# A change to a kernel

A Trainium2 kernel in raw Bass. Each change is traced through the code before it is run; then its result is given, and at the end why.

## The inputs

From the reference program:

~~~python
D_MODEL = 1024
BATCH = 1
SEQ = 2048
DEPTH = 2
DEC_BATCH = 8
DEC_SEQ = 1
PAST_LEN = 16384
PAGE_SIZE = 128
MIX_WIDTH = D_MODEL
GLA_WIDTH = MIX_WIDTH // 2
RET_WIDTH = MIX_WIDTH - GLA_WIDTH
GLA_HEADS = 4
GLA_DV = GLA_WIDTH // GLA_HEADS
GLA_DK = GLA_DV // 2
GLA_RANK = 16
GLA_GATE_TAU = 16.0
RET_HEADS = 4
RET_DV = RET_WIDTH // RET_HEADS
RET_DK = RET_DV // 2
IN_COLS = (2 * GLA_HEADS * GLA_DK + 2 * GLA_WIDTH + GLA_RANK
           + 2 * RET_HEADS * RET_DK + 2 * RET_WIDTH)
CHUNK = 64
ROPE_BASE = 10000.0
EPS = 1e-6
GN_EPS = 1e-5
kernel_name = 'hymba_gla_retnet_hybrid_step'
F32 = jnp.float32
_drawn_inputs = setup_inputs
def setup_inputs(seed: int = 0) -> dict:
    key = jax.random.key(seed)
    ks = jax.random.split(key, 14)
    nrm = jax.random.normal
    return {
        'x_prompt': nrm(ks[0], (BATCH, SEQ, D_MODEL), F32),
        'x_sample': nrm(ks[1], (DEC_BATCH, DEC_SEQ, D_MODEL), F32),
        'state_gla': nrm(ks[2], (DEPTH, DEC_BATCH, GLA_HEADS, GLA_DK, GLA_DV), F32),
        'state_ret': nrm(ks[3], (DEPTH, DEC_BATCH, RET_HEADS, RET_DK, RET_DV), F32),
        'norm_w': 1.0 + 0.05 * nrm(ks[4], (DEPTH, D_MODEL), F32),
        'w_in': nrm(ks[5], (DEPTH, D_MODEL, IN_COLS), F32) * D_MODEL ** -0.5,
        'gla_w2': nrm(ks[6], (DEPTH, GLA_RANK, GLA_HEADS * GLA_DK), F32) * GLA_RANK ** -0.5,
        'gla_b': 0.1 * nrm(ks[7], (DEPTH, GLA_HEADS * GLA_DK), F32),
        'gla_norm_w': 1.0 + 0.05 * nrm(ks[8], (DEPTH, GLA_DV), F32),
        'ret_norm_w': 1.0 + 0.05 * nrm(ks[9], (DEPTH, RET_WIDTH), F32),
        'ret_norm_b': 0.02 * nrm(ks[10], (DEPTH, RET_WIDTH), F32),
        'w_out': nrm(ks[11], (DEPTH, MIX_WIDTH, D_MODEL), F32) * MIX_WIDTH ** -0.5,
        'final_norm_w': 1.0 + 0.05 * nrm(ks[12], (D_MODEL,), F32),
    }
def setup_inputs(seed=0):
    import zlib
    import numpy as np
    out = dict(_drawn_inputs(seed))
    spreads = {}
    factors = {'ret_norm_b': 5.104}
    for name, (base, spread) in spreads.items():
        noise = np.random.default_rng([zlib.crc32(name.encode()), seed]).standard_normal(out[name].shape)
        drawn = base * np.exp(spread * noise) if base else spread * noise
        out[name] = __import__('jax').numpy.asarray(drawn.astype(out[name].dtype))
    for name, factor in factors.items():
        out[name] = (out[name] * factor).astype(out[name].dtype)
    return out
~~~

## The kernel

This version passes the check below. Parts that the changes do not touch are left out, as marked.

~~~python
import itertools
from contextlib import ExitStack
import numpy as np
import concourse.bass as bass
from concourse import mybir
D, SEQ, DEPTH, DECB, PAST = 1024, 2048, 2, 8, 16384
HEADS, DK, DV, RANK = 4, 64, 128, 16
EPS, GN_EPS, TAU, ROPE_BASE = 1e-6, 1e-5, 16.0, 10000.0
TOK = 128
BLK = 512
TPB = BLK // TOK
NBLK = SEQ // BLK
KT = D // 128
GATE = KT * RANK
# ... lines 15 to 19 left out
HALVES = 2 * (SLOTS - 1)
# ... lines 21 to 25 left out
V_X0, V_X1, V_MS, V_NV, V_LAST = 26, 27, 31, 32, 34
MID = TOK // 2 - 1
class Count:
    def __init__(self, sem, per, base=0):
        self.sem, self.per, self.base = sem, per, base
    def at(self, n, k):
        return n * self.per + (self.base + k)
def build(nc, d):
# ... lines 34 to 36 left out
    with ctx:
# ... lines 38 to 44 left out
        xn = sb("xn", [128, TPB, D])
        h_hi = sb("h_hi", [128, KT, BLK], f32r)
        h_lo = sb("h_lo", [128, KT, BLK], f32r)
        m_hi = sb("m_hi", [128, KT, BLK], f32r)
        m_lo = sb("m_lo", [128, KT, BLK], f32r)
# ... lines 50 to 56 left out
        k_t = region[:, 8192:9216].rearrange("p (i n) -> p i n", i=2)
        rope = sb("rope", [128, 2, BLK])
        ex = sb("ex", [128, 2, 2, BLK])
        fin_w = ex[:, 0, :, :].rearrange("p a n -> p (a n)")
        em = sb("em", [128, TPB, 2, 2])
        cc = sb("cc", [128, 2, TPB])
        spare = sb("spare", [128, 32])
# ... lines 64 to 70 stand in the diff
        s_ret = sb("s_ret", [128, 256])
        s_gla = sb("s_gla", [128, 256])
        s_mid = sb("s_mid", [128, 256])
        bns = sb("bns", [128, 2, HEADS, 6])
        agg = sb("agg", [128, 2, HEADS, 2])
        msq = sb("msq", [128, 2, HEADS])
# ... lines 77 to 86 left out
        gmask = sb("gmask", [128, TOK], u8)
        rmask = sb("rmask", [128, HEADS * TOK])
        kdec = sb("kdec", [128, HEADS])
        qdec = sb("qdec", [128, 2, TOK])
        small = sb("small", [128, 16])
        half = sb("half", [128, 24])
        nw = sb("nw", [128, KT])
        par = sb("par", [128, 17])
        parh = sb("parh", [128, 9])
        w2b = sb("w2b", [128, 256])
        wg = sb("wg", [128, KT, 32])
        bias_row = sb("bias_row", [128, 1])
# ... lines 99 to 107 left out
        hs = sb("hs", [128, KT, 32])
        ms = sb("ms", [128, KT, 32])
# ... lines 110 to 121 left out
        bank = [ctx.enter_context(nc.psum_tensor(f"bank{i}", [128, 512], f32)) for i in range(8)]
        P, ATT, OB, ST, X = bank[0:4], bank[4], bank[5], bank[6], bank[7]
        SC = (ATT[:, 0:256], OB[:, 0:256])
        OUT = (ATT[:, 256:512], OB[:, 256:512])
# ... lines 126 to 134 left out
        gate_x, cum_b = Count(sem("gate_x"), 2), Count(sem("cum_b"), 2)
# ... lines 136 to 138 left out
        lr_sb, gate_l, ex_sb, em_sb, ex_one = Count(sem("lr_sb"), 1), Count(sem("gate_l"), 6), Count(sem("ex_sb"), 4), Count(sem("em_sb"), 2), Count(sem("ex_one"), 2)
        k_raw, v_sb, g_tanh, o_sb = Count(sem("k_raw"), 2), Count(sem("v_sb"), 8), Count(sem("g_tanh"), 8), Count(sem("o_sb"), 8)
        m_aff, mhi_sb, hhi_sb, h_sb = Count(sem("m_aff"), 4), Count(sem("mhi_sb"), 8), Count(sem("hhi_sb"), 8), Count(sem("h_sb"), 8)
        la_sb, q_raw, rope_st, qk_gla = Count(sem("la_sb"), 2), Count(sem("q_raw"), 2), Count(sem("rope_st"), 16), Count(sem("qk_gla"), 4)
# ... lines 143 to 149 left out
        s_v = Count(sem("s_v"), V_LAST, base=V_LAST - V_X1)
# ... lines 151 to 156 left out
        columns = itertools.cycle(range(30))
# ... lines 158 to 169 left out
        def in_decode(h):
            kind, j = h // HALVES % NBLK, h % HALVES // 2 + 1
            return kind == 0 and j <= 24 or kind == 1 and j > 24
        def load_half(act, h):
# ... lines 174 to 180 left out
            elif h >= STAGES:
# ... lines 182 to 185 left out
        def split_hi(act, h):
# ... lines 187 to 191 left out
            c = slice(512 * (h % 2), 512 * (h % 2) + 512)
            nc.scalar.activation(w_hi[:, h // 2 % RING, c], stage(h), ACT.Copy).then_inc(hi_done, 1)
        def split_lo(pool, h):
# ... lines 195 to 197 left out
            r, c = h // 2 % RING, slice(512 * (h % 2), 512 * (h % 2) + 512)
            pool.tensor_tensor(w_lo[:, r, c], stage(h), w_hi[:, r, c].bitcast(f32), ALU.subtract).then_inc(lo_done, 1)
# ... lines 200 to 207 left out
        def tile_stats(vec, buf, t, halves=(0, 1)):
# ... lines 209 to 221 left out
        def next_stats(vec, m, first=False):
            if not first:
                vec.wait_ge(x_in.sem, x_in.at(m, 64))
            for t in range(TPB):
                if first:
                    vec.wait_ge(x_first[t], 16)
                i = tile_stats(vec, xn, t)
            i.then_inc(xstat.sem, 1)
            mean_square(vec, xstat, m)
        def next_norm(vec, m):
            vec.wait_ge(rstd_x.sem, rstd_x.at(m, 1))
            for t in range(TPB):
                i = vec.tensor_scalar(xn[:, t, :], xn[:, t, :], xrs[:, t:t + 1], None, ALU.mult)
            i.then_inc(xn_sb.sem, 1)
        def next_hi(act, m, k):
# ... lines 237 to 239 left out
            h4 = xn[:, :, 128 * k:128 * k + 128]
            nc.scalar.activation(h4, (X if k % 2 == 0 else ATT)[:, :].rearrange("p (t n) -> p t n", t=TPB), ACT.Copy, scale=nw[:, k:k + 1]).then_inc(h_sb.sem, 1)
            act.wait_ge(h_sb.sem, h_sb.at(m, k + 1))
            nc.scalar.activation(h_hi[:, k, :].rearrange("p (t n) -> p t n", t=TPB), h4, ACT.Copy).then_inc(hhi_sb.sem, 1)
        def next_lo(vec, m, k):
            vec.wait_ge(hhi_sb.sem, hhi_sb.at(m, k + 1))
            p4 = [a[:, k, :].rearrange("p (t n) -> p t n", t=TPB) for a in (h_lo, h_hi)]
            vec.tensor_tensor(p4[0], xn[:, :, 128 * k:128 * k + 128], p4[1].bitcast(f32), ALU.subtract).then_inc(hlo_sb.sem, 1)
        def next_transpose(pe, m, k):
            if k == 0:
                pe.wait_ge(xn_sb.sem, xn_sb.at(m, 1))
            dst = X if k % 2 == 0 else ATT
            if k >= 2:
                pe.wait_ge(h_sb.sem, h_sb.at(m, k - 1))
            for t in range(TPB):
                i = pe.transpose(dst[:, TOK * t:TOK * t + TOK], xn[:, t, 128 * k:128 * k + 128], ident[:, :])
# ... lines 256 to 258 left out
        def _(sp):
            def window(n, w):
                sp.wait_ge(slot_used, n * SLOTS + (w + RING))
            def load_next(m, t):
# ... lines 263 to 265 left out
                c = m % NBLK * BLK + t * TOK
                sp.dma_start(xn[:, t, :], src[c:c + TOK, :]).then_inc(x_in.sem if m > 0 else x_first[t], 16)
            def load_nw(m):
                sp.dma_start(nw[:, :], d["nw_all"][m, :, :]).then_inc(nw_in.sem, 16)
            def store_out(n, t):
                l, b = n // NBLK, n % NBLK
                rows = slice(b * BLK + t * TOK, b * BLK + t * TOK + TOK)
# ... lines 273 to 281 left out
            def load_par(l):
                sp.dma_start(par[:, :], d["par"][l, :, :]).then_inc(par_in, 16)
                sp.dma_start(w2b[:, :], d["w2b"][l, :, :]).then_inc(par_in, 16)
                sp.dma_start(wg[:, :, :], d["wg"][l, :, :, :]).then_inc(par_in, 16)
# ... lines 286 to 303 left out
            for dst, name in ((ident, "ident"), (xs, "x_sample"), (cum, "cum"), (rmask, "rmask"), (kdec, "kdec"), (qdec, "qdec"),
                              (small, "small"), (gsum, "gsum"), (fin4, "fin4"), (bias_row, "bias_row")):
                sp.dma_start(dst[:], d[name]).then_inc(const_in, 16)
            load_par(0)
            for n in range(DEPTH * NBLK):
# ... lines 309 to 312 left out
                for w in range(20):
# ... lines 314 to 324 left out
                    if b == 1:
# ... lines 326 to 331 left out
                        if w == 9:
                            sp.wait_ge(s_v.sem, s_v.at(l, V_SS[0]))
# ... lines 334 to 338 left out
                        if w == 19:
                            sp.wait_ge(s_v.sem, s_v.at(l, V_SS[1]))
# ... lines 341 to 343 left out
                if b == NBLK - 1 and l < DEPTH - 1:
                    sp.wait_ge(gate_x.sem, gate_x.at(n, 2))
                    sp.wait_ge(s_v.sem, s_v.at(l, V_LAST))
# ... lines 347 to 349 left out
                if b == 1:
                    sp.wait_ge(s_v.sem, s_v.at(l, V_SS[1]))
                for t in range(TPB):
                    window(n, 25 + t)
                    sp.dma_start(y_t[:, t, :], src[b * BLK + t * TOK:b * BLK + t * TOK + TOK, :]).then_inc(res_in.sem, 16)
# ... lines 355 to 364 left out
                if n == (DEPTH - 1) * NBLK + 2:
                    sp.wait_ge(s_v.sem, s_v.at(l, V_LAST))
# ... lines 367 to 376 left out
        def _(pool):
# ... lines 378 to 382 left out
            for c, (s, credit) in enumerate(((slot_used, RING), (stored.sem, 16), (y_add.sem, 8), (st_saved, 32))):
                pool.memset(tmp[:, 0, c:c + 1], 0.0).then_inc(s, credit)
            pool.wait_ge(sets, 5)
            def rsqrt(dst, src, s):
                pool.tensor_tensor(dst, src, half[0:dst.shape[0], 0:dst.shape[-1]], ALU.pow).then_inc(s, 1)
            def final_weight(n, i):
                b, t, c = n % NBLK, 2 + i // 2, slice(512 * (i % 2), 512 * (i % 2) + 512)
# ... lines 390 to 394 left out
            pool.wait_ge(s_v.sem, s_v.at(0, V_NV - V_LAST))
# ... lines 396 to 398 left out
            for l in range(DEPTH):
                def body(l, n, kind):
                    for w in range(SLOTS):
# ... lines 402 to 406 left out
                        if w == 16 and n % NBLK == 2:
                            pool.wait_ge(s_v.sem, s_v.at(l, V_NV))
# ... lines 409 to 417 left out
                        if w in (15, 20) and kind == 1:
                            pool.wait_ge(s_v.sem, s_v.at(l, V_SV[w // 20]))
                            rsqrt(ors[:, :], ovar[:, :], s_p.sem)
                        if 15 <= w < 19:
# ... lines 422 to 424 left out
                                pool.tensor_tensor(m_lo[:, g:g + 4, TOK * t:TOK * t + TOK], tmp[:, t % 2, :].rearrange("p (h n) -> p h n", h=4),
                                                   m_hi[:, g:g + 4, TOK * t:TOK * t + TOK].bitcast(f32), ALU.subtract).then_inc(mlo_sb.sem, 1)
# ... lines 427 to 433 left out
        def _(pe):
            pe.wait_ge(const_in, 160)
            def sample_sum(l):
                pe.wait_ge(s_v.sem, s_v.at(l, V_MS - V_LAST))
                if l > 0:
                    pe.wait_ge(o_sb.sem, o_sb.at((l - 1) * NBLK + 2, 4))
                pe.matmul((ATT if l > 0 else ST)[:, 0:2], gsum[:, :], sms[:, :], start=True, stop=True).then_inc(xsum_ps.sem, 1)
            sample_sum(0)
            for k in range(KT):
                next_transpose(pe, 0, k)
            for l in range(DEPTH):
                def body(l, n, kind):
                    def hT_slot0():
                        pe.wait_ge(hlo_sb.sem, hlo_sb.at(n, 8))
                        if n == 0:
                            sample_transposed(l)
# ... lines 450 to 457 stand in the diff
                            for k in range(KT):
                                i = pe.matmul(X[0:32, 128:136], wg[:, k, :], hs[:, k, 0:8], start=(k == 0), stop=(k == KT - 1))
                            i.then_inc(lrs_ps.sem, 1)
                    def sample_transposed(l):
                        pe.wait_ge(s_v.sem, s_v.at(l, 0))
                        for c in range(2):
                            i = pe.transpose(ST[:, 128 * c:128 * c + 128], xsn[:, 128 * c:128 * c + 128], ident[:, :])
                        i.then_inc(xs_t.sem, 1)
                    def unit_slot(u, s):
# ... lines 467 to 470 left out
                        for q in range(4):
# ... lines 472 to 475 left out
                            for kk in range(2):
# ... lines 477 to 480 left out
                                if natural:
                                    cols = slice(512 * kk, 512 * kk + 512)
                                    tile = slice(TOK * q, TOK * q + TOK)
                                    prods = [(a_hi[:, k, tile], w_hi[:, r, cols]), (a_hi[:, k, tile], w_lo[:, r, cols]), (a_lo[:, k, tile], w_hi[:, r, cols])]
                                else:
                                    cols = slice(512 * kk + 128 * q, 512 * kk + 128 * q + 128)
# ... lines 487 to 492 left out
                        if kind == 0 and u < 6:
# ... lines 494 to 499 left out
                        if kind == 1 and u >= 6:
                            if u == 6 and s == 0:
                                pe.wait_ge(s_v.sem, s_v.at(l, V_MIX))
                                pe.wait_ge(o_sb.sem, o_sb.at(n, 8))
                            if u == 7 and s == 0:
                                pe.wait_ge(s_v.sem, s_v.at(l, V_X0))
                            for kk in range(2):
                                k = (2 * s + kk + 4) % 8
                                for c in range(4):
                                    i = pe.matmul(OB[32 * c:32 * c + 32, 0:128], ms[:, k, :], stage(first + kk)[:, 128 * c:128 * c + 128],
                                                  start=(s == 0 and kk == 0), stop=(s == 3 and kk == 1))
                        i.then_inc(slot_used, 1)
                    def free_sample_bank(u):
                        if u == 1:
                            pe.wait_ge(z_sb.sem, z_sb.at(l, 1))
                        elif u == 2:
                            pe.wait_ge(kn_sb.sem, kn_sb.at(n, 2))
                        elif u == 3:
                            pe.wait_ge(sret_sb.sem, sret_sb.at(n, 4))
                        elif u == 4:
                            pe.wait_ge(z_sb.sem, z_sb.at(l, 4))
                        elif u == 5:
                            pe.wait_ge(kn_sb.sem, kn_sb.at(n, 4))
                    def z_transposed(dst, u):
                        pe.wait_ge(z_sb.sem, z_sb.at(l, u + 1))
                        pe.transpose(dst, z_u, ident[:, :]).then_inc(zt_ps.sem, 1)
                    def sample_outputs(g):
# ... lines 527 to 530 left out
                        pe.wait_ge(s_v.sem, s_v.at(l, V_SS[g]))
# ... lines 532 to 536 left out
                    def sample_outputs_t(g):
                        pe.wait_ge(s_v.sem, s_v.at(l, V_SN[g]))
                        pe.wait_ge(kn_sb.sem, kn_sb.at(n, 4)) if g else pe.wait_ge(o_sb.sem, o_sb.at(n, 4))
                        for c in range(4):
                            i = pe.transpose((ATT, X)[g][:, 128 * c:128 * c + 128], o_d[:, 128 * c:128 * c + 128], ident[:, :])
                        i.then_inc(ot_ps.sem, 1)
                    def sample_work(w):
                        if kind == 0:
                            if w == 2:
                                pe.wait_ge(lrs_sb.sem, lrs_sb.at(l, 1))
                                for q in range(2):
                                    i = pe.matmul(X[:, 144 + 8 * q:152 + 8 * q], w2b[0:32, 128 * q:128 * q + 128], lr_s[:, :], start=True, stop=True)
# ... lines 549 to 551 left out
                            if w == 13:
                                pe.wait_ge(o_sb.sem, o_sb.at(n, 4))
                                z_transposed(ATT[:, 0:128], 2)
                            if w == 17:
                                pe.wait_ge(zt_sb.sem, zt_sb.at(l, 2))
                                z_transposed(ATT[:, 0:128], 3)
                            if w == 25:
                                pe.wait_ge(o_sb.sem, o_sb.at(n, 8))
                                z_transposed(ATT[:, 0:128], 5)
                        if kind == 1:
# ... lines 562 to 570 left out
                    def free_bank(u, q):
                        if u == 0:
                            pe.wait_ge(y_add.sem, n * 8 + (4 + q + 1))
                        elif u == 1:
                            pe.wait_ge(q_raw.sem, q_raw.at(n, q + 1)) if q < 2 else pe.wait_ge(k_raw.sem, k_raw.at(n, q - 1))
                        elif u == 2:
                            pe.wait_ge(v_sb.sem, v_sb.at(n, q + 1))
                        elif u == 3:
                            pe.wait_ge(g_silu.sem, g_silu.at(n, q + 1))
                        elif u == 4:
                            pe.wait_ge(qk_gla.sem, qk_gla.at(n, q + 1))
                        elif u == 5:
                            pe.wait_ge(v_sb.sem, v_sb.at(n, 4 + q + 1))
                        elif u == 6:
# ... lines 585 to 587 left out
                    def keys_natural(g):
                        if g == 0:
                            pe.wait_ge(rope_st.sem, rope_st.at(n, 8))
                            pe.wait_ge(em_sb.sem, em_sb.at(n, 1))
                            if kind == 0:
                                pe.wait_ge(zt_sb.sem, zt_sb.at(l, 1))
                        else:
# ... lines 595 to 597 left out
                            if kind == 0:
                                pe.wait_ge(zt_sb.sem, zt_sb.at(l, 3))
                            if kind == 1:
                                pe.wait_ge(s_v.sem, s_v.at(l, V_SO[0]))
                        for t in range(TPB):
                            for p in range(2):
                                c = 256 * (t % 2) + 128 * p
                                i = pe.transpose((X, ATT)[t // 2][:, c:c + 128], k_t[:, p, TOK * t:TOK * t + TOK], ident[:, :])
                            if t % 2 == 1:
                                i.then_inc(kn_ps.sem, 1)
                    def scores(g, t):
                        tile = slice(TOK * t, TOK * t + TOK)
# ... lines 610 to 616 left out
                        for p in range(2):
                            for hh in range(2):
                                r = slice(64 * hh, 64 * hh + 64)
                                i = pe.matmul(SC[hh][:, 128 * p:128 * p + 128], k_t[r, p, tile], q_t[r, p, tile], start=True, stop=True)
                        i.then_inc(att_ps.sem, 1)
                    def outputs(g, t):
                        tile = slice(TOK * t, TOK * t + TOK)
# ... lines 624 to 626 left out
                        if t == 0 and kind == 0:
# ... lines 628 to 635 left out
                        for p in range(2):
                            for hh in range(2):
                                h, c = 2 * p + hh, slice(128 * p, 128 * p + 128)
                                pe.matmul(OUT[hh][:, c], a[:, h, :], v_n[:, t, 128 * h:128 * h + 128], start=(p == 0), stop=False, skip_group_check=True)
                        for p in range(2):
                            for hh in range(2):
                                r, c = slice(64 * hh, 64 * hh + 64), slice(128 * p, 128 * p + 128)
                                i = pe.matmul(OUT[hh][:, c], q_t[r, p, tile], s[r, c], start=False, stop=(p == 1), skip_group_check=True)
                        i.then_inc(o_ps.sem, 1)
                    def state_update(g, t):
                        if g == 1 and t == 0 and kind == 1:
                            pe.wait_ge(od_sb.sem, od_sb.at(l, 2))
                        for p in range(2):
                            for hh in range(2):
                                h, r = 2 * p + hh, slice(64 * hh, 64 * hh + 64)
                                i = pe.matmul(ST[r, 128 * p:128 * p + 128], k_n[:, t, 64 * h:64 * h + 64], v_n[:, t, 128 * h:128 * h + 128], start=True, stop=True)
                        i.then_inc(st_ps.sem, 1)
                    def mixed_t(g, t):
                        pe.wait_ge(normed.sem, normed.at(n, 4 * g + t + 1))
                        dst = X if g == 0 or t % 2 == 0 else ST
                        if g == 0:
                            pe.wait_ge(kn_sb.sem, kn_sb.at(n, 2)) if t == 0 else pe.wait_ge(m_aff.sem, m_aff.at(n, t))
                            if kind == 0:
                                pe.wait_ge(z_sb.sem, z_sb.at(l, 3))
                            if kind == 1:
                                pe.wait_ge(od_sb.sem, od_sb.at(l, 1))
                        elif t < 2:
                            pe.wait_ge(kn_sb.sem, kn_sb.at(n, 4))
                            pe.wait_ge(sgla_sb.sem, sgla_sb.at(n, 8))
                            if kind == 0:
                                pe.wait_ge(z_sb.sem, z_sb.at(l, 6))
                            if kind == 1:
                                pe.wait_ge(s_v.sem, s_v.at(l, V_SO[1]))
                        else:
                            pe.wait_ge(mix_sb.sem, mix_sb.at(n, 4 + t - 1))
                        for h in range(HEADS):
                            i = pe.transpose(dst[:, 128 * h:128 * h + 128], o_n[:, t, 128 * h:128 * h + 128], ident[:, :])
                        i.then_inc(mt_ps.sem, 1)
                    hT_slot0()
                    sample_work(0)
                    for w in range(1, SLOTS):
                        u, s = (w - 1) // 4, (w - 1) % 4
                        if u == 6 and s == 0:
# ... lines 679 to 693 stand in the diff
                                for t in range(TPB):
                                    i = pe.matmul(dst[:, TOK * t:TOK * t + TOK], la[:, t, 128 * p:128 * p + 128], cum[:, :], start=True, stop=True)
                                i.then_inc(cum_b.sem, 1)
                        if w in (7, 19):
                            keys_natural(w // 19)
                        for g, first in ((0, 8), (1, 20)):
# ... lines 700 to 711 left out
                        if 27 <= w < 31:
                            for k in (2 * (w - 27), 2 * (w - 27) + 1):
                                if k == 0:
                                    pe.wait_ge(mix_sb.sem, mix_sb.at(n, 7))
                                if k == 1:
                                    pe.wait_ge(att_sb.sem, att_sb.at(n, 8))
                                    if kind == 0:
# ... lines 719 to 726 left out
        def _(act):
# ... lines 728 to 738 left out
            for k in range(KT):
                next_hi(act, 0, k)
            for l in range(DEPTH):
                def body(l, n, kind):
                    def z_out(w):
# ... lines 744 to 746 left out
                        elif u == 4:
                            act.wait_ge(v_out, l * 32 + 16)
                        act.wait_ge(slot_used, n * SLOTS + (w + RING))
                        dst = z_v if u in (1, 4) else z_u
                        nc.scalar.activation(dst, (ST if Z_BANK[u] == "S" else X)[:, 0:128], ACT.Copy).then_inc(z_sb.sem, 1)
                    def sample_work(w):
                        if kind == 1 and w in (12, 18):
# ... lines 754 to 756 left out
                        if kind != 0:
                            return
                        if w == 2:
                            act.wait_ge(lrs_ps.sem, lrs_ps.at(l, 1))
                            nc.scalar.activation(lr_s[0:RANK, :], X[0:RANK, 128:136], ACT.Copy).then_inc(lrs_sb.sem, 1)
                        if w == 3:
# ... lines 763 to 767 left out
                            nc.scalar.activation(gt[:, :], gt[:, :], ACT.Ln, bias=1.0).then_inc(gl_s.sem, 1)
                        if w in (7, 14, 18, 26):
                            c = (7, 14, 18, 26).index(w)
                            act.wait_ge(zt_ps.sem, zt_ps.at(l, c + 1))
                            nc.scalar.activation(z_t[:, 4 * c:4 * c + 4, :], (X[:, 256:384] if c == 0 else ATT[:, 0:128]).rearrange("p (a b) -> p a b", b=32)[:, :, 0:8],
                                                 ACT.Copy).then_inc(zt_sb.sem, 1)
                        if w == 7:
                            act.wait_ge(s_v.sem, s_v.at(l, V_LA))
                            nc.scalar.activation(al[:, :], al[:, :], ACT.Exp, scale=1.0 / TAU).then_inc(al_s.sem, 1)
                        if w == 27:
                            act.wait_ge(zt_sb.sem, zt_sb.at(l, 4))
                            for g in range(2):
                                nc.scalar.activation(sg_s[:, 32 * g:32 * g + 32].rearrange("p (a b) -> p a b", b=8), z_t[:, 4 + 8 * g:8 + 8 * g, :],
                                                     ACT.Tanh, scale=0.5).then_inc(tg_s.sem, 1)
                    for w in range(SLOTS):
# ... lines 783 to 789 stand in the diff
                            for q in range(2):
                                wait_bank(act, n, 0, 2 + q)
                                nc.scalar.activation(k_t[:, q, :], P[2 + q][:, :], ACT.Copy).then_inc(k_raw.sem, 1)
                        if w in (9, 21):
                            g = w // 21
                            if g == 0 and n <= NBLK * (DEPTH - 1):
# ... lines 796 to 805 left out
                                nc.scalar.activation(g_t[:, q, :], P[q][:, :], ACT.Tanh, scale=0.5).then_inc(g_tanh.sem, 1)
                        if kind == 0 and w in Z_READ:
                            z_out(w)
                        for h in (2 * (w + AHEAD - 1), 2 * (w + AHEAD - 1) + 1) if w > 0 else ():
                            split_hi(act, n * HALVES + h)
                            load_half(act, n * HALVES + h + 2)
# ... lines 812 to 818 stand in the diff
                                act.wait_ge(gate_l.sem, gate_l.at(n, 3 * hf + 2))
                                nc.scalar.activation(tmp[:, hf, :], tmp[:, hf, :], ACT.Ln, bias=1.0).then_inc(gate_l.sem, 1)
                        if w == 6:
                            for p, src in ((0, ATT), (1, OB)):
                                act.wait_ge(cum_b.sem, cum_b.at(n, p + 1))
                                if p == 0 and n > NBLK * (DEPTH - 1):
# ... lines 825 to 827 left out
                                nc.scalar.activation(em[:, :, p, 0], src[:, MID:BLK:TOK], ACT.Exp).then_inc(em_sb.sem, 1)
                            for p in range(2):
                                act.wait_ge(ex_sb.sem, ex_sb.at(n, 2 * p + 2))
                                nc.scalar.activation(ex[:, p, :, MID:BLK:TOK], half[:, 0:2 * TPB].rearrange("p (a b) -> p a b", a=2), ACT.Exp, scale=0.0).then_inc(ex_one.sem, 1)
# ... lines 832 to 843 left out
                        if 14 <= w < 18:
# ... lines 845 to 848 left out
                            for h in range(HEADS):
                                i = nc.scalar.activation(tmp[:, t % 2, 128 * h:128 * h + 128], X[:, 128 * h:128 * h + 128], ACT.Identity,
                                                         scale=parh[:, 1 + h:2 + h], bias=parh[:, 5 + h:6 + h])
                            i.then_inc(m_aff.sem, 1)
                        if 15 <= w < 19:
                            t = w - 15
                            act.wait_ge(mix_sb.sem, mix_sb.at(n, t + 1))
                            nc.scalar.activation(m_hi[:, 4:8, TOK * t:TOK * t + TOK], tmp[:, t % 2, :].rearrange("p (h n) -> p h n", h=4), ACT.Copy).then_inc(mhi_sb.sem, 1)
# ... lines 857 to 862 left out
        def _(vec):
# ... lines 864 to 866 left out
            def step(i):
                i.then_inc(s_v.sem, 1)
            def sample_stats(l):
                step(vec.bn_stats(sbn[:, :], xs[:, :]))
                vec.wait_ge(s_v.sem, s_v.at(l, V_X1 + 1 - V_LAST))
                apart()
                step(vec.bn_aggr(sagg[:, :], sbn[:, :]))
                vec.wait_ge(s_v.sem, s_v.at(l, V_X1 + 2 - V_LAST))
                step(vec.tensor_tensor(smsq[:, :], sagg[:, 0:1], sagg[:, 0:1], ALU.mult))
                vec.wait_ge(s_v.sem, s_v.at(l, V_X1 + 3 - V_LAST))
                step(vec.tensor_tensor(sms[:, 0:1], smsq[:, :], sagg[:, 1:2], ALU.add))
            def sample_mean(l):
                vec.wait_ge(xsum_ps.sem, xsum_ps.at(l, 1))
                step(vec.tensor_scalar(svar[:, :], (ATT if l > 0 else ST)[:, 0:1], EPS, None, ALU.add))
            def sample_norm(l):
# ... lines 882 to 885 left out
                else:
                    vec.wait_ge(s_v.sem, s_v.at(l, -1))
                    step(vec.tensor_tensor(xsn[:, :], xsn[:, :], fin4[:, :], ALU.mult))
            vec.tensor_scalar(gmask[:, :], rmask[:, 0:TOK], 0.0, None, ALU.is_gt)
            for a in (hs, ms):
                vec.tensor_copy(a[:, :, 8:32], spare[:, 31:32].unsqueeze(2).to_broadcast([128, KT, 24]))
# ... lines 892 to 896 left out
            for k in range(KT):
                next_lo(vec, 0, k)
            for l in range(DEPTH):
                def body(l, n, kind):
                    def done(k):
                        vec.wait_ge(s_v.sem, s_v.at(l, k))
# ... lines 903 to 912 left out
                    def sample_gate():
                        vec.wait_ge(gl_s.sem, gl_s.at(l, 3))
                        step(vec.scalar_tensor_tensor(al[:, :], X[:, 144:160], 0.0, gt[:, :], ALU.min, ALU.subtract))
                    def sample_q_ret():
# ... lines 917 to 926 left out
                        for hh in range(2):
                            r = slice(64 * hh, 64 * hh + 64)
                            vec.tensor_copy(q_s[r, 0, :, :, hh], rot[r, 0:2, :])
                        step(vec.tensor_copy(k_s[:, 0, :, :], rot[:, 2:4, :]))
                    def sample_q_gla():
                        vec.wait_ge(zt_sb.sem, zt_sb.at(l, 3))
                        for hh in range(2):
                            r = slice(64 * hh, 64 * hh + 64)
# ... lines 935 to 975 left out
                    def sample_normed(g):
                        vec.wait_ge(s_p.sem, s_p.at(l, g + 1))
                        for c in range(4):
                            oc = o_d[:, 128 * c:128 * c + 128]
                            if g == 0:
                                i = vec.tensor_scalar(oc, oc, oagg[:, c, 0:1], ors[:, c:c + 1], ALU.subtract, ALU.mult)
# ... lines 982 to 984 left out
                    def sample_affine(g):
                        vec.wait_ge(ot_ps.sem, ot_ps.at(l, g + 1))
                        src = (ATT, X)[g][:, :].rearrange("p (i a j r) -> p i a j r", i=2, a=2, j=4)
                        dst = o_s[:, 32 * g:32 * g + 32].rearrange("p (i h a j) -> p i h a j", i=2, h=2, a=2)
                        for i in range(2):
                            for hh in range(2):
                                h = 2 * i + hh
                                if g == 0:
                                    x = vec.tensor_scalar(dst[:, i, hh, :, :], src[:, i, :, :, hh], parh[:, 1 + h:2 + h], parh[:, 5 + h:6 + h], ALU.mult, ALU.add)
                                else:
                                    x = vec.tensor_scalar(dst[:, i, hh, :, :], src[:, i, :, :, hh], parh[:, 0:1], None, ALU.mult)
                        step(x)
                    def sample_mixed():
# ... lines 998 to 1003 left out
                        for g in range(2):
                            c = slice(32 * g, 32 * g + 32)
                            i = vec.tensor_tensor(ms[:, 4 - 4 * g:8 - 4 * g, 0:8], o_s[:, c].rearrange("p (a b) -> p a b", b=8), sg_s[:, c].rearrange("p (a b) -> p a b", b=8), ALU.mult)
                        step(i)
                    def sample_residual(u):
                        vec.wait_ge(slot_used, n * SLOTS + (4 * (6 + u) + 5 + RING))
                        c = slice(128 * u, 128 * u + 128)
                        step(vec.tensor_tensor(xs[:, c], OB[:, 0:128], xs[:, c], ALU.add))
                    def sample_work(w):
                        if kind == 0:
# ... lines 1014 to 1019 left out
                        if kind == 1:
# ... lines 1021 to 1042 left out
                        if n % NBLK == 2:
                            if w == 8:
                                done(V_X1)
# ... lines 1046 to 1048 left out
                    def keys(g):
                        for hf, src in ((0, X), (1, ATT)):
                            vec.wait_ge(kn_ps.sem, kn_ps.at(n, 2 * g + hf + 1))
                            dst = k_n[:, 2 * hf:2 * hf + 2, :]
                            if g == 0:
                                vec.tensor_tensor(dst.rearrange("p t (h n) -> p t h n", h=HEADS), src[:, :].rearrange("p (t h n) -> p t h n", t=2, h=HEADS),
                                                  kdec[:, :].unsqueeze(1).unsqueeze(3).to_broadcast([128, 2, HEADS, DK]), ALU.mult).then_inc(kn_sb.sem, 1)
                            else:
                                vec.tensor_copy(dst, src[:, :].rearrange("p (t n) -> p t n", t=2)).then_inc(kn_sb.sem, 1)
                    def scores(g, t):
# ... lines 1059 to 1061 left out
                        for hh in range(2):
# ... lines 1063 to 1066 left out
                            else:
                                i = vec.copy_predicated(a_gla[:, :, :].rearrange("p (i h) n -> p i h n", h=2)[:, :, hh, :],
                                                        gmask[:, :].unsqueeze(1).to_broadcast([128, 2, TOK]), a3)
                        i.then_inc(att_sb.sem, 1)
                    def state(g, t):
                        vec.wait_ge(st_ps.sem, st_ps.at(n, 4 * g + t + 1))
                        if g == 0:
                            if t > 0:
                                vec.wait_ge(sret_sb.sem, sret_sb.at(n, t))
                            for p in range(2):
                                c = slice(128 * p, 128 * p + 128)
# ... lines 1078 to 1083 left out
                        for p in range(2):
                            c = slice(128 * p, 128 * p + 128)
# ... lines 1086 to 1108 left out
                    def norm(g, t):
                        z = t % 2
                        vec.wait_ge(rstd_o.sem, rstd_o.at(n, 4 * g + t + 1))
                        for h in range(HEADS):
                            oh = o_n[:, t, 128 * h:128 * h + 128]
                            if g == 0:
                                i = vec.tensor_scalar(oh, oh, agg[:, z, h, 0:1], rstd[:, z, h:h + 1], ALU.subtract, ALU.mult)
# ... lines 1116 to 1122 left out
                    def mixed(g, t):
                        gate = g_t[:, :, TOK * t:TOK * t + TOK]
                        dst = tmp[:, t % 2, :].rearrange("p (h n) -> p h n", h=HEADS)
                        if g == 0:
# ... lines 1127 to 1129 left out
                            vec.tensor_tensor(dst, dst, gate, ALU.mult).then_inc(mix_sb.sem, 1)
                        else:
# ... lines 1132 to 1136 left out
                            vec.scalar_tensor_tensor(dst, src, parh[:, 0:1], gate, ALU.mult, ALU.mult).then_inc(mix_sb.sem, 1)
                            tile = slice(TOK * t, TOK * t + TOK)
                            vec.wait_ge(mix_sb.sem, mix_sb.at(n, 4 + t + 1))
                            vec.tensor_copy(m_hi[:, 0:4, tile], dst).then_inc(mhi_sb.sem, 1)
                            vec.wait_ge(mhi_sb.sem, mhi_sb.at(n, 4 + t + 1))
                            vec.tensor_tensor(m_lo[:, 0:4, tile], dst, m_hi[:, 0:4, tile].bitcast(f32), ALU.subtract).then_inc(mlo_sb.sem, 1)
                    def rotate():
                        for p in range(2):
# ... lines 1145 to 1147 left out
                            elif p == 0:
                                vec.wait_ge(yn_sb.sem, yn_sb.at((n - 1) % NBLK, 2))
                            q4 = [a.rearrange("p (t n) -> p t n", t=TPB) for a in (q_t[:, p, :], P[p][:, :])]
                            vec.tensor_tensor(q4[0], q4[1], qdec[:, p, :].unsqueeze(1).to_broadcast([128, TPB, TOK]), ALU.mult).then_inc(q_raw.sem, 1)
                        vec.wait_ge(rope_in.sem, rope_in.at(n, 16))
                        vec.wait_ge(la_sb.sem, la_sb.at(n, 2))
                        c = 0
                        for i_ in (2, 3, 0, 1):
                            buf = q_t[:, i_, :] if i_ < 2 else k_t[:, i_ - 2, :]
# ... lines 1157 to 1170 left out
                            c += 4
                    if n == 0:
                        sample_start(l)
                    for w in range(1, SLOTS):
                        if kind == 0 and w == 2:
                            clear_states()
# ... lines 1177 to 1184 stand in the diff
                            vec.wait_ge(ex_one.sem, ex_one.at(n, 2))
                            vec.wait_ge(em_sb.sem, em_sb.at(n, 2))
                            for p in range(2):
                                i = vec.tensor_tensor(cc[:, p, 0:TPB - 1], ex[:, p, 0, TOK - 1:BLK - TOK:TOK], em[:, 1:TPB, p, 0], ALU.mult)
                            i.then_inc(cc_sb.sem, 1)
                            for p in range(2):
                                c = slice(128 * p, 128 * p + 128)
# ... lines 1192 to 1195 left out
                        if w == 17:
# ... lines 1197 to 1199 left out
                            for p in range(2):
                                wait_bank(vec, n, 3, 2 + p)
                                vec.tensor_tensor(k_t[:, p, :], P[2 + p][:, :], ex[:, p, 1, :], ALU.mult).then_inc(qk_gla.sem, 1)
# ... lines 1203 to 1206 left out
                        if w == 18 and kind == 1:
# ... lines 1208 to 1248 left out
                    if kind == 1:
# ... lines 1250 to 1261 left out
def rotary_tables():
    row = np.arange(128) % 64
# ... lines 1264 to 1275 left out
    qdec = np.stack([gamma[2 * p + head][:, None] ** (np.arange(TOK) + 1.0)[None, :] for p in range(2)], axis=1).astype(np.float32)
# ... lines 1277 to 1280 left out
    for p in range(2):
        small[:, 4 + p] = gamma[2 * p + head]
        small[:, 6 + p] = gamma[2 * p + head] ** TOK
    return out, qdec, small, gamma
def kernel(x_prompt, x_sample, state_gla, state_ret, norm_w, w_in, gla_w2, gla_b,
# ... lines 1286 to 1288 left out
    f = {k: np.asarray(v) for k, v in dict(x_prompt=x_prompt, x_sample=x_sample, state_gla=state_gla, state_ret=state_ret,
         norm_w=norm_w, w_in=w_in, gla_w2=gla_w2, gla_b=gla_b, gla_norm_w=gla_norm_w, ret_norm_w=ret_norm_w,
# ... lines 1291 to 1304 left out
    for l in range(DEPTH):
        par[l, :, 0:8] = f["norm_w"][l].reshape(KT, 128).T
        par[l, :, 8] = f["gla_norm_w"][l]
        par[l, :, 9:13] = f["ret_norm_w"][l].reshape(HEADS, DV).T
        par[l, :, 13:17] = f["ret_norm_b"][l].reshape(HEADS, DV).T
    nw_all = np.stack([par[min(m // NBLK, DEPTH - 1), :, 0:8] for m in range(DEPTH * NBLK + 1)])
# ... lines 1311 to 1321 stand in the diff
    rope, qdec, small, gamma = rotary_tables()
    s_, t_ = np.arange(TOK)[:, None], np.arange(TOK)[None, :]
    cum = (((s_ <= t_).astype(np.float32) - (s_ <= MID)) / TAU).astype(np.float32)
    cum[:, MID] = ((s_ <= MID) / TAU)[:, 0]
    rmask = np.stack([(s_ <= t_) * gamma[h] ** -(s_ + 1.0) * DK ** -0.5 for h in range(HEADS)], axis=1).reshape(128, 512).astype(np.float32)
    kdec = (gamma[None, :] ** (TOK - 1.0 - np.arange(TOK))[:, None] * DK ** -0.5).astype(np.float32)
# ... lines 1328 to 1333 left out
    ins = dict(
        x_prompt=f["x_prompt"].reshape(SEQ, D), x_sample=by_group(f["x_sample"]),
        state_gla=state_in(f["state_gla"], np.arange(64)), state_ret=state_in(f["state_ret"], perm),
        w_slots=slots, par=par, nw_all=nw_all, w2b=w2b, wg=wg, bias_row=bias_row, rope=rope, small=small, cum=cum, rmask=rmask, kdec=kdec, qdec=qdec,
# ... lines 1338 to 1343 left out
    for name, a in ins.items():
        arrays["in_" + name] = np.ascontiguousarray(a)
        d[name] = nc.dram_tensor("in_" + name, a.shape, mybir.dt.from_np(a.dtype), kind="ExternalInput").ap()
    for name, shape in outs.items():
        kind = "Internal" if name in ("acts", "v_s") else "ExternalOutput"
        d[name] = nc.dram_tensor("out_" + name, shape, mybir.dt.float32, kind=kind).ap()
# ... lines 1350 to 1359 left out
    same = np.arange(64)
# ... lines 1361 to 1363 left out
~~~

## The check

Each version is built for the chip and then run in the instruction-level simulator with its race detector on. The run must end, and the outputs must be finite and agree with the reference within bounds. A version can fail by a data race, a semaphore race, a deadlock, NaN or inf, wrong values, a read of memory that it has not written, or a refusal by the build. The simulator fills memory that was never written with NaN and refuses most reads of bytes that still belong to an earlier tile.

## Change 1, to the kernel above

~~~diff
--- before.py
+++ after.py
@@ -64,7 +64,7 @@
         la = sb("la", [128, TPB, 256])
         tmp = sb("tmp", [128, 2, BLK])
         r_tmp = tmp[:, 0, :]
-        lr_t = k_t[:, 0, :]
+        lr_t = k_t[:, 0, 0:TOK]
         k_n = sb("k_n", [128, TPB, 256])
         a_ret = tmp[:, 1, :].rearrange("p (h n) -> p h n", h=HEADS)
         a_gla = sb("a_gla", [128, HEADS, TOK])
@@ -450,8 +450,8 @@
                         if kind == 0:
                             pe.wait_ge(par_in, l * 48 + 48)
                         for k in range(KT):
-                            r = slice(32 * (k % 4), 32 * (k % 4) + 32)
-                            i = pe.matmul(ATT[r, :].rearrange("p (t n) -> p t n", t=TPB), wg[:, k, :], xn[:, :, 128 * k:128 * k + 128], start=(k < 4), stop=(k >= 4))
+                            for t in range(TPB):
+                                i = pe.matmul(ATT[32 * t:32 * t + 32, 0:TOK], wg[:, k, :], xn[:, t, 128 * k:128 * k + 128], start=(k == 0), stop=(k == KT - 1))
                         i.then_inc(slot_used, 1)
                         if kind == 0:
                             pe.wait_ge(s_v.sem, s_v.at(l, V_H))
@@ -679,15 +679,16 @@
                             pe.wait_ge(mlo_sb.sem, mlo_sb.at(n, 4))
                         unit_slot(u, s)
                         if w == 1:
-                            for hf, dst in ((0, ATT), (1, OB)):
-                                if hf == 0:
-                                    pe.wait_ge(lr_sb.sem, lr_sb.at(n, 1))
-                                elif kind == 2:
-                                    pe.wait_ge(s_v.sem, s_v.at(l, V_X1))
-                                for t2 in range(2):
-                                    t = 2 * hf + t2
-                                    i = pe.matmul(dst[:, 256 * t2:256 * t2 + 256], lr_t[:, TOK * t:TOK * t + TOK], w2b[:, :], start=True, stop=True)
-                                i.then_inc(gate_x.sem, 1)
+                            pe.wait_ge(lr_sb.sem, lr_sb.at(n, 1))
+                            if kind == 2:
+                                pe.wait_ge(s_v.sem, s_v.at(l, V_X1))
+                            for t in range(TPB):
+                                r, dst = slice(32 * t, 32 * t + 32), (ATT, OB)[t % 2]
+                                if t == 2:
+                                    pe.wait_ge(gate_x.sem, gate_x.at(n, 1))
+                                i = pe.matmul(dst[:, 256 * (t // 2):256 * (t // 2) + 256], lr_t[r, :], w2b[r, :], start=True, stop=True)
+                                if t % 2 == 1:
+                                    i.then_inc(gate_x.sem, 1)
                         if w == 4:
                             for p, dst in ((0, ATT), (1, OB)):
                                 pe.wait_ge(la_sb.sem, la_sb.at(n, 2))
@@ -783,7 +784,7 @@
                         if w == 1:
                             act.wait_ge(slot_used, n * SLOTS + (1 + RING))
                             act.wait_ge(const_in, 160)
-                            nc.scalar.activation(lr_t, ATT[:, :], ACT.Identity, bias=bias_row[:, :]).then_inc(lr_sb.sem, 1)
+                            nc.scalar.activation(lr_t, ATT[:, 0:TOK], ACT.Identity, bias=bias_row[:, :]).then_inc(lr_sb.sem, 1)
                             if n > NBLK * (DEPTH - 1):
                                 final_scale(n - 1)
                         if w == 5:
@@ -812,7 +813,7 @@
                         sample_work(w)
                         if w == 2:
                             for hf, src in ((0, ATT), (1, OB)):
-                                act.wait_ge(gate_x.sem, gate_x.at(n, hf + 1))
+                                act.wait_ge(gate_x.sem, gate_x.at(n, 2))
                                 nc.scalar.activation(tmp[:, hf, :], src[:, :], ACT.Abs).then_inc(gate_l.sem, 1)
                                 act.wait_ge(gate_l.sem, gate_l.at(n, 3 * hf + 1))
                                 nc.scalar.activation(tmp[:, hf, :], tmp[:, hf, :], ACT.Exp, scale=-1.0).then_inc(gate_l.sem, 1)
@@ -1177,8 +1178,8 @@
                         if w in (3, 4):
                             hf = w - 3
                             vec.wait_ge(gate_l.sem, gate_l.at(n, 3 * hf + 3))
-                            vec.scalar_tensor_tensor(la[:, 2 * hf:2 * hf + 2, :].rearrange("p a n -> p (a n)"), (ATT, OB)[hf][:, :], 0.0, tmp[:, hf, :],
-                                                     ALU.min, ALU.subtract).then_inc(la_sb.sem, 1)
+                            vec.scalar_tensor_tensor(la[:, hf:TPB:2, :], (ATT, OB)[hf][:, :].rearrange("p (a n) -> p a n", a=2), 0.0,
+                                                     tmp[:, hf, :].rearrange("p (a n) -> p a n", a=2), ALU.min, ALU.subtract).then_inc(la_sb.sem, 1)
                         if w == 5:
                             rotate()
                         if w == 8:
@@ -1311,11 +1312,11 @@
     w2b = np.zeros((DEPTH, 128, 256), np.float32)
     for j in range(4):
         w2b[:, 32 * j:32 * j + RANK] = f["gla_w2"]
-    w2b[:, RANK] = f["gla_b"]
+        w2b[:, 32 * j + RANK] = f["gla_b"]
     wg = np.zeros((DEPTH, 128, KT, 32), np.float32)
     wg[:, :, :, 0:RANK] = w_in[:, :, cols[4]:cols[5]].reshape(DEPTH, KT, 128, RANK).transpose(0, 2, 1, 3)
     bias_row = np.zeros((128, 1), np.float32)
-    bias_row[RANK] = 1.0
+    bias_row[RANK::32] = 1.0
     def state_in(s, order):
         s = s[:, :, :, order, :].reshape(DEPTH, DECB, 2, 2, 64, DV)
         return np.ascontiguousarray(s.transpose(0, 2, 3, 4, 1, 5).reshape(DEPTH * 2, 128, DECB, DV))
~~~

### Trace

**Step 1. The diff in order.**
- Hunk 1: `lr_t` shrinks from `k_t[:, 0, :]` to `k_t[:, 0, 0:TOK]`.
- Hunk 2: the slot 0 low-rank product on PE. Token tile t now goes to `ATT[32*t:32*t+32, 0:TOK]` and accumulates over k. `slot_used` stays on the last matmul.
- Hunk 3: the gate product after slot 1. Operands are `lr_t[r, :]` and `w2b[r, :]`, banks ATT and OB alternate, a PE wait on `gate_x` appears before t=2, and the `V_X1` wait moves ahead of all four matmuls.
- Hunk 4: ACT copies `ATT[:, 0:TOK]` into `lr_t`.
- Hunk 5: ACT waits for `gate_x.at(n, 2)` for both halves.
- Hunk 6: VectorE writes `la[:, hf:TPB:2, :]`.
- Hunk 7: on the host, `gla_b` sits in rows 16, 48, 80, 112 of `w2b`, and `bias_row` is 1.0 in the same rows.

**Step 2. Are the slot 0 operands the right ones?** `next_hi` writes `h4 = xn[:, :, 128*k:128*k+128]` from a transposed bank, so `xn[c, t, 128k+j]` is channel 128k+c of token 128t+j. For k=0, t=0 the product is `wg[:, 0, :]` (128 by 32) against `xn[:, 0, 0:128]` (128 by 128), giving 32 by 128 in partitions 0 to 31. For k=3, t=2 it adds channels 384 to 511 into partitions 64 to 95. For k=7, t=3 it finishes partitions 96 to 127. Each quadrant now holds the complete sum for one token tile, where the old code held a partial sum over two k values for all tokens.

**Step 3. Do the four open groups in ATT destroy each other?** `start=(k == 0)` is issued for t=0,1,2,3 in turn, and all four stay open until k=7. The Trainium skill's PSUM page makes the zero region of a first matmul the bank times the quadrants it writes. Here t=0 clears only partitions 0 to 31 and t=3 only 96 to 127. The columns are the same, the quadrants are not, so the groups are independent. All these matmuls use the full 128 rows, so no two row tiles are involved; different column tiles may share a bank.

**Step 4. Is ATT free at slot 0, and is its reader ordered?** `hT_slot0` waits for `hlo_sb.at(n, 8)`. That comes from `next_lo` with k=7, which waits for `hhi_sb` 8, which follows `h_sb` 8, the last ACT read of the ATT transposes. ACT then waits for `slot_used` at `n*SLOTS + (1+RING)`, which the matmul k=7, t=3 raises, and reads columns 0 to 127 of all four quadrants. Rows 17 to 31 of each were written with zero, because `wg` is zero there. Every byte read has been written.

**Step 5. Does the constant row survive?** The PSUM row 32t+16 is zero and `bias_row[RANK::32]` sets partitions 16, 48, 80, 112. After Identity, `lr_t` row 32t+16 is 1.0. On the host, `w2b[:, 32*j+RANK] = f["gla_b"]` is now inside the loop, of shape (DEPTH, 256) on both sides. The gate for tile t is lr times `gla_w2` plus one `gla_b`, once. The printed sample product reads `w2b[0:32]`, whose row 16 is still `gla_b` and whose other rows are unchanged.

**Step 6. Are the K=32 operands legal?** For t=3, `lr_t[96:128, :]` is 32 by 128 and `w2b[96:128, :]` is 32 by 256, both starting at partition 96, and the output covers 128 partitions of OB. The skill's TensorE page admits row positions 0, 32, 64 and 96, matching both operands' start. The output is 256 fp32 columns, 1 KiB of a 2 KiB bank.

**Step 7. Can two row tiles meet in one bank?** This is the dangerous point, since such writes raise a collision.
- t=0: row tile 0, ATT columns 0:256.
- t=1: row tile 32, OB columns 0:256, increments `gate_x` to 2n+1.
- t=2: row tile 64, ATT columns 256:512, behind `pe.wait_ge(gate_x.sem, gate_x.at(n, 1))`, thus 2n+1.
- t=3: row tile 96, OB columns 256:512, increments to 2n+2.

The pair t=0 with t=1 overlaps in different banks. The increment sits on t=1, not t=0; the TensorE page states that matmuls complete in program order, so t=0 has landed as well when the wait passes. The same wait covers t=1 before t=3. The earlier writers of ATT are closed by `lr_sb`, which follows their `slot_used`. The unit matmuls on either side of this block are the remaining neighbours; the deciding destination lines are left out, but the bank tests `free_bank` and `wait_bank` belong to P, and the next printed ATT/OB product, `cum`, first waits for `la_sb.at(n, 2)`.

**Step 8. Does clearing bits at t=2 lose t=0?** `start=True` clears bits of ATT in all quadrants, not data. The t=0 group was closed with `stop=True` and nothing accumulates on it again. Its columns keep their values.

**Step 9. Is OB free, and can the moved wait deadlock?** For kind 2 the residual reader of OB is `sample_residual(1)` in the previous block. It waits for `slot_used` of `n*SLOTS + 33 + RING` with that block's n, which the last unit slot of that block satisfies. PE has passed all of these before reaching body n, so `V_X1` does not need the ATT half of the new gate product. VectorE's `done(V_X1)` at w=8 is a wait, not its producer. The call of `sample_residual` itself is left out, yet its wait is the printed one, of block kind 1. No cycle appears.

**Step 10. ACT's reads.** Both halves wait for 2n+2. With only 2n+1 for ATT, columns 256:512 would be missing; the changed line prevents it and also keeps PE out of ATT while ACT reads. Per block there are still exactly two increments, so SP's `gate_x.at(n, 2)` before reloading parameters still means all four matmuls finished reading `w2b`.

**Step 11. The la mapping.** At hf=0, `la[:, 0:4:2, :]` is tiles 0 and 2, and ATT holds t=0 then t=2. At hf=1, tiles 1 and 3 match OB. Output, PSUM input and `tmp` are all [128, 2, 256]. One input is in PSUM and one in SBUF. The `cum` matmuls wait for both increments, so neither half is consumed early.

**Step 12. Lifetime of the smaller lr_t.** It is a subset of the old bytes, so earlier orders on `k_t` cover it. The next overwrite is ACT's `k_t` copy at w=5, after ACT itself waited for `gate_x` 2n+2 at w=2, which includes the t=3 read. No printed reader takes columns 128 to 511 as low-rank data.

**Step 13. Weighing.** No fault was found. The riskiest new access is the t=2 write into ATT from another row tile than t=0; the wait on `gate_x.at(n, 1)` together with in-order matmul completion closes it. Residual doubt lies in a builder limit on start partition 96 and in omitted lines. The forecast is a pass.

Verdict before the run: it passes the check (chance of passing: 88 in 100).

### Result

The version passed the check. It also gave the right result on a Trainium2 chip.

## Why change 1 passed

A near version failed with a data race:

~~~text
PsumBankConflict: PSUM bank conflict (core 0): PE WRITE(bank4) and the earlier PE WRITE(bank4) both use PSUM bank 4, partitions 0-31, and nothing orders them: the earlier instruction is PE instruction #108 and engine PE is only synchronized with PE instructions through #67. PSUM collision: two Tensor Engine matmuls from different row tiles (stationary operands at SBUF partitions 0 and 32, tiling mode 32x128) write the same PSUM bank quadrant (partitions 0-127 and 0-127) without ordering. The PE array runs different row tiles of one tiling mode concurrently; on trn2 this is NRT error 1004 (PSUM_COLLISION) at 4 or more fp32 columns per matmul and silently wrong sums at 1-2 columns.
[cut]
~~~

From that version to this one:

~~~diff
--- before.py
+++ after.py
@@ -683,7 +683,9 @@
                             if kind == 2:
                                 pe.wait_ge(s_v.sem, s_v.at(l, V_X1))
-                            for t in (0, 2, 1, 3):
-                                r, dst = slice(32 * t, 32 * t + 32), (ATT, OB)[t // 2]
-                                i = pe.matmul(dst[:, 256 * (t % 2):256 * (t % 2) + 256], lr_t[r, :], w2b[r, :], start=True, stop=True)
+                            for t in range(TPB):
+                                r, dst = slice(32 * t, 32 * t + 32), (ATT, OB)[t % 2]
+                                if t == 2:
+                                    pe.wait_ge(gate_x.sem, gate_x.at(n, 1))
+                                i = pe.matmul(dst[:, 256 * (t // 2):256 * (t // 2) + 256], lr_t[r, :], w2b[r, :], start=True, stop=True)
                                 if t % 2 == 1:
                                     i.then_inc(gate_x.sem, 1)
@@ -812,5 +814,5 @@
                         if w == 2:
                             for hf, src in ((0, ATT), (1, OB)):
-                                act.wait_ge(gate_x.sem, gate_x.at(n, hf + 1))
+                                act.wait_ge(gate_x.sem, gate_x.at(n, 2))
                                 nc.scalar.activation(tmp[:, hf, :], src[:, :], ACT.Abs).then_inc(gate_l.sem, 1)
                                 act.wait_ge(gate_l.sem, gate_l.at(n, 3 * hf + 1))
@@ -1177,6 +1179,6 @@
                             hf = w - 3
                             vec.wait_ge(gate_l.sem, gate_l.at(n, 3 * hf + 3))
-                            vec.scalar_tensor_tensor(la[:, 2 * hf:2 * hf + 2, :].rearrange("p a n -> p (a n)"), (ATT, OB)[hf][:, :], 0.0, tmp[:, hf, :],
-                                                     ALU.min, ALU.subtract).then_inc(la_sb.sem, 1)
+                            vec.scalar_tensor_tensor(la[:, hf:TPB:2, :], (ATT, OB)[hf][:, :].rearrange("p (a n) -> p a n", a=2), 0.0,
+                                                     tmp[:, hf, :].rearrange("p (a n) -> p a n", a=2), ALU.min, ALU.subtract).then_inc(la_sb.sem, 1)
                         if w == 5:
                             rotate()
~~~

The easiest place to break is the second pair of gate products. The row tiles at partitions 0 and 64 both write `ATT`, and those at 32 and 96 both write `OB`, all over 128 output partitions. Disjoint columns do not help: the Trainium skill's PSUM page says different row tiles may not access one bank at the same time and leaves the synchronization to software.

Here t=0 and t=1 go to different banks. Before t=2 stands `pe.wait_ge(gate_x.sem, gate_x.at(n, 1))`, value 2n+1, raised only by the completion of t=1. The TensorE page has matmuls complete in program order, so t=0 has completed too, and both banks are safe for t=2 and t=3.

The near version issued `for t in (0, 2, 1, 3)` into `(ATT, OB)[t // 2]` with no wait between row tiles. That put t=0 and t=1 in `ATT`, which is bank 4. The message names two PE writes to bank 4 from row tiles 0 and 32, PE being synchronized with itself only through #67 while the earlier write is #108. It matches that pair; t=2 and t=3 in `OB` had the same shape but are not named.

The new bank map makes `ATT` complete only after t=2, hence ACT's `gate_x.at(n, 2)` and the write to `la[:, hf:TPB:2, :]`.

The trace in hindsight. The forecast was right. Step 7 decided it: it lists row tile and bank for each t, places the 2n+1 increment on t=1, and uses in-order completion to cover t=0. Steps 10 and 11 correctly follow the new bank map to ACT and VectorE. Step 7 rested on left-out lines for the destinations of the neighbouring unit matmuls. Step 9 took the residual call from outside the printed lines and traced earlier readers of `OB` for kind 2 only, so the other kinds stayed unargued. The passes in simulator and on chip settle the doubt of step 13 about start partition 96.

To carry over. To carry over, as a rule: when a full-height matmul is cut into matmuls on different 32-partition row tiles, list row tile and PSUM bank for each in issue order, and look for a semaphore wait on a completed matmul or an explicit drain between any two row tiles that write the same bank quadrant, even at disjoint columns.
